# A change to a kernel

A Trainium2 kernel in raw Bass. Each change is traced through the code before it is run; then its result is given, and at the end why.

## The inputs

From the reference program:

~~~python
D_MODEL = 1024
BATCH = 1
SEQ = 512
DEPTH = 1
EPS = 1e-6
POOL_WINDOWS = (2, 4, 8, 16)
POOL_GROUPS = 4
POOL_WIDTH = D_MODEL // 2
POOL_GROUP_DIM = POOL_WIDTH // POOL_GROUPS
DN_HEADS = 8
DN_HEAD_DIM = 128
DN_WIDTH = DN_HEADS * DN_HEAD_DIM
CONV_WIDTH = 4
CHUNK = 64
PEER_HEADS = 8
N_KEYS = 128
N_EXPERTS = N_KEYS * N_KEYS
PEER_TOPK = 16
PEER_HALF = 128
PEER_QUERY_DIM = 2 * PEER_HALF
PEER_BLOCK = 64
SPLIT_POINTS = (
    POOL_WIDTH,
    POOL_WIDTH + 3 * DN_WIDTH,
    POOL_WIDTH + 4 * DN_WIDTH,
    POOL_WIDTH + 4 * DN_WIDTH + DN_HEADS,
    POOL_WIDTH + 4 * DN_WIDTH + 2 * DN_HEADS,
    POOL_WIDTH + 4 * DN_WIDTH + 2 * DN_HEADS + D_MODEL,
)
IN_COLS = POOL_WIDTH + 4 * DN_WIDTH + 2 * DN_HEADS + 2 * D_MODEL
HEAD_DIM = 64
NSA_HEADS = 8
NSA_KV_HEADS = 2
SWA_HEADS = 8
SWA_KV_HEADS = 2
CMP_BLOCK = 32
CMP_STRIDE = 16
CMP_HIDDEN = 256
SLC_BLOCK = 64
N_SELECT = 16
NSA_WINDOW = 512
SWA_WINDOW = 128
Q_BLOCK = 128
RMS_EPS = 1e-6
NEG = -1e30
def setup_inputs(seed=0):
    out = dict(first_inputs(seed))
    for name, value in second_inputs(seed + 1).items():
        if name != "x":
            out[name + "_2"] = value
    return out
def setup_inputs(seed=0):
    import zlib
    import numpy as np
    out = dict(_drawn_inputs(seed))
    spreads = {}
    factors = {'b_ada_2': 4.03, 'g_post_2': 2.67, 'pe_cmp_k_2': 64.0, 'pe_cmp_v_2': 8.0}
    for name, (base, spread) in spreads.items():
        noise = np.random.default_rng([zlib.crc32(name.encode()), seed]).standard_normal(out[name].shape)
        drawn = base * np.exp(spread * noise) if base else spread * noise
        out[name] = __import__('jax').numpy.asarray(drawn.astype(out[name].dtype))
    for name, factor in factors.items():
        out[name] = (out[name] * factor).astype(out[name].dtype)
    return out
~~~

## The kernel

This version passes the check below. Parts that the changes do not touch are left out, as marked.

~~~python
import numpy as np
import concourse.bass as bass
from concourse import mybir
from contextlib import ExitStack
D = 1024
S = 512
P = 128
KT = D // P
TT = S // P
HEADS = 8
HD = 128
TOPK = 16
RING = 8
EPS = 1e-6
EXPERTS_A = 128
GROUP = 4
BLOCK_T = 64
ND = 384
# ... lines 19 to 22 left out
AHEAD = 32
LOOKED = 128 - AHEAD
# ... lines 25 to 52 left out
class Steps:
    def __init__(self, sem, first, names):
        self.sem, self.at = sem, {}
        for name in first:
            self.at[0, name] = len(self.at) + 1
        for rnd in range(HEADS // 2):
            for name in names:
                if name[0] != "+":
                    self.at[rnd, name] = len(self.at) + 1
                elif rnd < HEADS // 2 - 1:
                    self.at[rnd + 1, name[1:]] = len(self.at) + 1
    def done(self, rnd, name):
        return self.at[rnd, name]
def program(nc, x_in, stream, params_in, consts_in, keys_in, out):
# ... lines 67 to 70 left out
    hidden_dram = nc.dram_tensor("hidden", [EXPERTS_A, P, ND], f32).ap()
    gate_dram = nc.dram_tensor("gate_matrix", [CD, P, EXPERTS_A, BLOCK_T], f32).ap()
    value_dram = nc.dram_tensor("look_values", [P * EXPERTS_A * P], f32).ap()
    first_values = value_dram[0:AHEAD * P * P].rearrange("(a p t) -> a p t", p=P, t=P)
    later_values = value_dram[AHEAD * P * P:].rearrange("(t e) -> t e", e=LOOKED * P)
    with ExitStack() as ctx:
        def sb(name, cols, dt=f32):
            return ctx.enter_context(nc.sbuf_tensor(name, [P, cols], dt))
        def sem(name):
            return ctx.enter_context(nc.semaphore(name))
# ... lines 81 to 90 left out
        ps = ctx.enter_context(nc.psum_tensor("ps", [P, 8, 512], f32))
# ... lines 92 to 99 left out
        def view(base, at, *dims):
            n = int(np.prod(dims))
            assert at + n <= base.shape[1], (at, dims)
            v = base[:, at:at + n]
# ... lines 104 to 114 left out
        class Region:
            def __init__(self, base, at=0):
                self.base, self.at = base, at
            def take(self, *dims):
                v = view(self.base, self.at, *dims)
                self.at += int(np.prod(dims))
                return v
# ... lines 122 to 133 left out
        SIDE = r1.at
# ... lines 135 to 138 left out
            def __init__(self, region):
                t = region.take
                self.sq, self.ed, self.et, self.df = t(2, S), t(TT, HD), t(TT, HD), t(TT, HD)
                self.lk, self.t, self.tt, self.vb = t(TT, HD), t(TT, HD), t(TT, HD), t(TT, HD)
                self.kt, self.state, self.r, self.vn = t(TT, HD), t(HD), t(HD), t(HD)
                self.rqk = t(2, 8)
                self.egl, self.edl, self.oss, self.ors = t(TT), t(TT), t(TT), t(TT)
                self.gu = self.sq[:, 0, :].rearrange("p (c t) -> p c t", c=TT)
                self.x = self.sq[:, 1, :].rearrange("p (c t) -> p c t", c=TT)
        slots = [Slot(Region(acts)), Slot(Region(work, SIDE))]
        ADA_ROWS = view(work, SIDE, 8 * P)
        IN_HI = -(-r1.at // 8) * 8
        r2 = Region(work)
        r2.take(2 * KT * S)
        QP = r2.take(4, S)
        PICK_AT = r2.at
        keys = r2.take(16, P)
        SC, SC2, CAND2 = r2.take(2, TT, P), r2.take(TT, P), r2.take(TT, 128)
        V1, I1 = r2.take(TT, 16, TOPK), r2.take(TT, 16, TOPK)
        BITS = r2.take(4, 512)
        assert r2.at == PICK_AT + 8192
        PICK = [nc.alloc_sbuf_tensor_at(f"pick_{z}", [P, TOPK * 512], mybir.dt.bfloat16, offset=work_at + 4 * (PICK_AT + 4096 * z))[:, :]
                .rearrange("p (j n) -> p j n", j=TOPK) for z in range(2)]
        CAND, I1F = r2.take(TT, 128), r2.take(TT, 16, TOPK)
        CAND_FLAT = CAND.rearrange("p c n -> p (c n)")
        TOP, POS, PF = r2.take(TT, 8, TOPK), r2.take(TT, 8, TOPK), r2.take(2, TT, 8, TOPK)
        GSUM = r2.take(TT, 8)
# ... lines 166 to 173 stand in the diff
            return view(t, 0, *dims)
        XH, XL = split_at("x_hi", work_at, 0, KT, S), split_at("x_lo", work_at, 4096, KT, S)
        DH, RING_LO = split_at("down_hi", work_at, 28672, 2, 1024), split_at("ring_lo", ring_at, 0, RING, 1024)
        r3 = Region(work, 8192)
        ONE_A, ONE_B = r3.take(16, P), r3.take(16, P)
        GB = r3.take(EXPERTS_A, BLOCK_T)
        SH, SL = split_at("look_hi", work_at, 12288, 2, GROUP, 1024), split_at("look_lo", work_at, 20480, 2, GROUP, 1024)
        W_NEXTQ = split_at("w_hi_q_next", work_at, PICK_AT + 6144, 1024)
        UH, UL = split_at("up_hi", work_at, 8192, 4, 1024), split_at("up_lo", work_at, 12288, 4, 1024)
        WH, WL = split_at("act_hi", work_at, 16384, 4, LD), split_at("act_lo", work_at, 16384 + 4 * LD, 4, LD)
        HD_IN = view(work, 18432, 2, GROUP, LD)
        GG = view(work, 26624, 2, CD, GROUP, BLOCK_T)
        ROW = view(work, 20480, ROWS, 1024)
        YTOK = (view(work, 25600, 1024), view(work, 6144, 1024))
        Y_BACK = view(work, 4096, TU, 1024)
        ROW_IDX, HID_IDX = (TR.take(2, P).bitcast(u32) for x in range(2))
        GATE_L, HID_L, W_L = TR.take(2, P), TR.take(P), TR.take(P)
        PF_FLAT = PF.rearrange("p z c h k -> p (z c h k)")
        SEL_L, TILE_L, TILE_Q = view(PF_FLAT, 0, 2, 2 * P), view(PF_FLAT, 4 * P, 2 * P), view(PF_FLAT, 6 * P, 2 * P).bitcast(u32)
        I1F_FLAT = I1F.rearrange("p c n j -> p (c n j)")
        LOOK_T, COL_L, COL_V, COL_W = view(I1F_FLAT, 0, 2 * P), *(view(I1F_FLAT, 2 * P + x, 1) for x in range(3))
        assert SIDE == 48 * S
        assert max(r2.at, r3.at) <= 28672 and TR.at <= 2 * KT * S
        X_LO = split_at("xn_lo", acts_at, KT * S, KT, S)
        W_NEXT1 = split_at("w_hi_1_next", work_at, 20 * S, 1024)
        X_HI1, W_HI1 = split_at("xn_hi_1", acts_at, 0, KT, S), split_at("w_hi_1", work_at, IN_HI, 2, 1024)
        XA_HI = nc.alloc_sbuf_tensor_at("pool_hi", [P, 4 * (16 + S)], mybir.dt.float32r, offset=work_at + 4 * SIDE)[:, :]\
# ... lines 201 to 209 left out
        W_NEXT2 = split_at("w_hi_2_next", work_at, r5.at + KT * S + 2048, 1024)
        X_HI2, W_HI2 = split_at("xn_hi_2", work_at, r5.at, KT, S), split_at("w_hi_2", work_at, r5.at + KT * S, 2, 1024)
        assert r5.at + KT * S + 3072 <= 31600
# ... lines 213 to 243 left out
        A_STEPS = ["ktok", "e", "eg", "lts"]
        V_STEPS = ["vb", "gu", "bkk", "diff", "l", "tt", "at", "t"]
        for l in range(1, LEVELS):
            T_STEPS += [f"x{l}", f"tx{l}"]
            A_STEPS += [f"x{l}"]
            V_STEPS += [f"u{l}"]
        T_ENDS, A_ENDS = [[], []], [[], []]
        for c in range(TT):
            V_STEPS += [f"r{c}"] * (c > 0) + [f"s{c}"] * (c < TT - 1) + [f"o{c}"]
            for p in range(2):
                T_ENDS[p] += [f"pq{c}"] * (c > 0) + [f"v{c}", f"os{c}"] + ["+sumsq"] * (c == p + 1)
                A_ENDS[p] += [f"vn{c}"] + ["+sq"] * (c == p)
        dT = [Steps(sem(f"delta_pe_{p}"), ["sumsq", "spread"], T_STEPS + T_ENDS[p] + ["+spread", "turn_o"]) for p in range(2)]
        dA = [Steps(sem(f"delta_act_{p}"), ["sq", "root"], A_STEPS + A_ENDS[p] + ["+root", "oroot"]) for p in range(2)]
        dV = [Steps(sem(f"delta_dve_{p}"), ["rd", "norm"], V_STEPS + ["+rd", "dg", "+norm", "fin"]) for p in range(2)]
        dG = [Steps(sem(f"delta_pool_{p}"), [], ["mask", "etm", "lk1", "kdec"] + [f"lk{l}" for l in range(2, LEVELS)])
              for p in range(2)]
        merged = sem("merged")
        sc_done, sc_ready, topk_done, cand_ready = (sem(n) for n in (
            "sc_done", "sc_ready", "topk_done", "cand_ready"))
        cand_used, picked, ident_half = sem("cand_used"), sem("picked"), sem("ident_half_ready")
        gd_ready, ge_ready, gate_ready = sem("gd_ready"), sem("ge_ready"), sem("gate_ready")
        turned, turned_read = sem("turned"), sem("turned_read")
        onehot_a, onehot_b, gated_a = sem("onehot_a"), sem("onehot_b"), sem("gated_a")
        ada_rows, ada_turned = sem("ada_rows"), sem("ada_turned")
        token_mm, gate_out = sem("token_mm"), sem("gate_out")
        gate_written = sem("gate_written")
        look_hi, look_lo, look_gelu = sem("look_hi"), sem("look_lo"), sem("look_gelu")
        look_stored = [sem(f"look_stored_{p}") for p in range(2)]
        gate_loaded = [sem(f"gate_loaded_{p}") for p in range(2)]
        gelu_done, w_done, y_done, acc_done = sem("gelu_done"), sem("w_done"), sem("y_done"), sem("acc_done")
        hidden_stored = [sem(f"hidden_stored_{p}") for p in range(2)]
        hidden_loaded = [sem(f"hidden_loaded_{p}") for p in range(2)]
        x_hi, x_lo, prod_done = (sem(n) for n in ("x_hi", "x_lo", "prod_done"))
        down_hi, down_lo, up_hi, up_lo = (sem(n) for n in ("down_hi", "down_lo", "up_hi", "up_lo"))
        ada_read = sem("ada_read")
        fill_free, gates_stored = sem("fill_free"), [sem(f"gates_stored_{b}") for b in range(2)]
        gates_loaded, gates_ready = [sem(f"gates_loaded_{t}") for t in range(8)], sem("gates_ready")
        index_ready, row_used, w_look = sem("index_ready"), sem("row_used"), sem("w_look")
        row_loaded = [sem(f"row_loaded_{b}") for b in range(ROWS)]
        value_loaded = [sem(f"value_loaded_{b}") for b in range(4)]
        w_hi = sem("w_hi")
        xn_hi, xn_lo = sem("xn_hi"), sem("xn_lo")
        tile_hi, tile_lo, ba_hi, ba_lo = sem("tile_hi"), sem("tile_lo"), sem("ba_hi"), sem("ba_lo")
        dup_done, xc_ready, cb_ready = sem("dup_done"), sem("xc_ready"), sem("cb_ready")
        v_ready, hid_ready, kv_done, kc_ready = sem("v_ready"), sem("hid_ready"), sem("kv_done"), sem("kc_ready")
        at_scored, at_scaled, at_exp, at_fac = sem("at_scored"), sem("at_scaled"), sem("at_exp"), sem("at_fac")
        at_read, at_weighted = sem("at_read"), sem("at_weighted")
        at_turned, at_copied, at_out, o_ready = sem("at_turned"), sem("at_copied"), sem("at_out"), sem("o_ready")
        dve_out, pool_out, out_written = sem("dve_out"), sem("pool_out"), sem("out_written")
        UNITS = [(kind, h) for h in range(8) for kind in ("cmp", "slc", "win")] + [("swa", h) for h in range(8)]
        def turns(kind):
            if kind == "cmp":
                return [(0, range(TT))]
            if kind == "swa":
                return [(k, range(k, min(k + 2, TT))) for k in range(TT)]
            return [(k, range(k, TT)) for k in range(TT)]
        OUT_UNITS = [u for u, (kind, h) in enumerate(UNITS) if h % 2 == 1 and kind in ("win", "swa")]
        CHUNKS = [0]
        for kind, _ in UNITS:
            CHUNKS.append(CHUNKS[-1] + len(turns(kind)))
        def score_at(kind, i):
            if kind == "cmp":
                return 0, i * NC_CMP
            if kind == "swa":
                return ((0, 0), (0, 128), (1, 0), (1, 256))[i]
            return ((1, 384), (2, 0), (1, 0), (0, 0))[i]
        def key_cols(kind, i):
            if kind == "cmp":
                return NC_CMP, 0
            if kind == "swa":
                return (2 * P, (i - 1) * P) if i else (P, 0)
            return (i + 1) * P, 0
        DOWN0, LOOK0, UP0 = STREAM["experts"], STREAM["experts"] + AHEAD, STREAM["experts"] + LOOKED + EXPERTS_A
        UP_PARTS = [(0, 0), (1, 0), (0, 1), (1, 1)]
        BACK_BANK = (0, 1, 6, 7, 2, 4, 3, 5)
        def up_bank(c, h):
            return 2 + 2 * c + h
        def down_seq(a):
            return DOWN0 + a if a < AHEAD else DOWN0 + LOOKED + a
        def stored_by(a):
            return 32 * (a // 2 + 1) if a < AHEAD else 16 * AHEAD // 2 + 16 * (a // 2 + 1)
        def looked_by(x):
            return max(0, min(P, (x - 4) * 142 // 100))
        def fill_seq(f):
            return STREAM["fill_0"] if f == 0 else STREAM["fill_1"] if f == 1 else STREAM["fill_2"] + f - 2
        def in2_seq(t):
            return STREAM["w_in_2"] + t if t < 25 else fill_seq(t - 25)
        def filled_in(u, places):
            return [4 + (3 * u + p) // KT for p in places if (3 * u + p) % KT == KT - 1]
        def nth(base, later):
            return base[0] if later is None else later * base[1] + base[0]
        def pair_side(v, level, side):
            return v.rearrange("p (a s n) -> p a s n", s=2, n=2 ** level)[:, :, side, :]
        IN_TILES, DN_TILES, Q_TILES, IN2_TILES, OUT_TILES = 56, 16, 16, 41, 16
        SPLIT_BEFORE = {STREAM["w_in"]: 0, STREAM["dn_up"]: IN_TILES, STREAM["query"]: IN_TILES + DN_TILES,
                        STREAM["w_in_2"]: IN_TILES + DN_TILES + Q_TILES,
                        STREAM["o_nsa"]: IN_TILES + DN_TILES + Q_TILES + IN2_TILES}
        def query_tile(t):
            return W_NEXTQ if t == 2 else DH[:, t % 2, :]
        SUM_BANK, FINAL_BANK = 7, 6
        SQ_MIX, SQ_FFN, SQ_MID, SQ_POST = (KT * x for x in range(4))
        SUM_MIX, SUM_FFN, SUM_MID, SUM_FINAL, SUM_POST = range(1, 6)
        X_IN, X_DELTA, X_MERGED, X_IN2, X_ATTN, X_MERGED2 = range(6)
        block = ctx.enter_context(nc.Block())
        @block.sync
        def _(sp):
            for q in range(4):
                sp.dma_start(view(acts, q * 2 * S, 2 * S), x_in[:, q * 2 * S:(q + 1) * 2 * S]).then_inc(x_part[q], 16)
            sp.wait_ge(x_part[3], 16)
            for s in range(RING):
                sp.dma_start(ring[:, s, :], stream[s, :, :]).then_inc(w_loaded[s], 16)
                if s == 2:
                    sp.dma_start(consts[:, 2 * P:], consts_in[:, 2 * P:]).then_inc(consts_loaded, 16)
            e0 = STREAM["experts"]
            na, nd = STREAM["ada"], STREAM["dn_up"]
            for a, b, at in ((RING, na, RING), (na, nd, na + 32), (nd, e0, na), (e0, e0 + RING, e0)):
                with sp.Fori(0, (b - a) // RING) as i:
                    for s in range(RING):
                        sp.wait_ge(tile_done, i * RING + (a - RING + s + 1))
                        sp.dma_start(ring[:, s, :], stream[ds(i * RING + (at + s), 1), :, :]
                                     .rearrange("o p n -> p (o n)")).then_inc(w_loaded[s], 16)
            def load_acts(g, par):
                sp.dma_start(HD_IN[:, par, :, :], hidden_dram[ds(g * GROUP, GROUP), :, 0:LD].rearrange("e p t -> p e t"))\
                    .then_inc(hidden_loaded[par], 16)
                sp.dma_start(GG[:, par, :, :, :].rearrange("p c e t -> p c (e t)"),
                             gate_dram[:, :, ds(g * GROUP, GROUP), :].rearrange("c p e t -> p c (e t)"))\
                    .then_inc(gate_loaded[par], 16)
# ... lines 372 to 381 stand in the diff
                             .rearrange("o p n -> p (o n)")).then_inc(w_loaded[a % RING], 16)
            for a in range(RING, AHEAD):
                sp.wait_ge(tile_done, down_seq(a - RING) + 1)
                load_down(a)
                store_hidden(a - RING)
            for t in range(RING):
                sp.wait_ge(tile_done, down_seq(AHEAD - RING + t) + 1)
                load_down(AHEAD + t)
                store_hidden(AHEAD - RING + t)
            with sp.Fori(0, LOOKED // RING - 1) as p:
                for s in range(RING):
                    sp.wait_ge(look_lo, p * RING + (s + 1))
                    load_down(AHEAD + RING + s, p)
            for s in range(RING):
                sp.wait_ge(look_lo, LOOKED - RING + s + 1)
                load_down(AHEAD + s)
            with sp.Fori(0, 11) as p:
                for a in range(AHEAD + RING, AHEAD + 2 * RING):
                    sp.wait_ge(tile_done, p * RING + (down_seq(a - RING) + 1))
                    load_down(a, p)
                    store_hidden(a - RING, p)
            for s in range(RING):
                sp.wait_ge(tile_done, down_seq(120 + s) + 1)
                sp.dma_start(ring[:, s, :], stream[e0 + 8 + s + (0 if s < 4 else 4), :, :]).then_inc(w_loaded[s], 16)
                store_hidden(120 + s)
                if s < 2:
                    sp.wait_ge(gate_written, 16 * CD)
                    for par in range(2):
                        sp.wait_ge(hidden_stored[par], stored_by(6 + par))
                    load_acts(s, s)
            for par in range(2):
                sp.wait_ge(hidden_stored[par], stored_by(126 + par))
            with sp.Fori(0, 14) as p:
                for s in range(RING):
                    sp.wait_ge(tile_done, p * RING + (UP0 + s + 1))
                    sp.dma_start(ring[:, s, :], stream[ds(p * 16 + (e0 + 24 + s + (0 if s < 4 else 4)), 1), :, :]
                                 .rearrange("o p n -> p (o n)")).then_inc(w_loaded[s], 16)
                    if s % GROUP == 1:
                        sp.wait_ge(w_done, p * RING + (4 if s < 4 else 8))
                        load_acts(p * 2 + (2 if s < 4 else 3), s // GROUP)
            for s in range(RING):
                sp.wait_ge(tile_done, UP0 + 112 + s + 1)
                sp.dma_start(ring[:, s, :], stream[e0 + 248 + s, :, :]).then_inc(w_loaded[s], 16)
                if s % GROUP == 1:
                    sp.wait_ge(w_done, 112 + (4 if s < 4 else 8))
                    load_acts(30 + s // GROUP, s // GROUP)
            def dram_of(n):
                n -= STREAM["w_in_2"]
                for at, count, dram in ((0, 16, 0), (16, 5, 32), (21, 4, 37), (25, 1, 16), (26, 4, 41), (30, 1, 17),
                                        (31, 4, 45), (35, 14, 18), (49, 16, 49)):
                    if at <= n < at + count:
                        return STREAM["experts"] + 2 * EXPERTS_A + dram + n - at
            fills = {fill_seq(f): f for f in range(16)}
            for n in range(STREAM["w_in_2"], N_STREAM):
                sp.wait_ge(tile_done, n - RING + 1)
                if n - RING == STREAM["o_nsa"]:
                    sp.wait_ge(at_out, len(UNITS))
                    for b in range(2):
                        sp.wait_ge(gates_stored[b], 16 * 8)
                    for t in range(8):
                        sp.dma_start(GT2[:, 2 * t:2 * t + 2, :], gates_dram[2 * t:2 * t + 2, :, :].rearrange("d p t -> p d t"))\
                            .then_inc(gates_loaded[t], 16)
                sp.dma_start(ring[:, n % RING, :], stream[dram_of(n), :, :]).then_inc(w_loaded[n % RING], 16)
# ... lines 445 to 456 left out
        def _(pool):
# ... lines 458 to 522 left out
                g_.tensor_tensor(XN[:, d, :], GT[:, d, :], GT[:, 8 + d, :], ALU.add).then_inc(merged, 1)
            add_squares(SQ1, norm_sq, SQ_FFN, norm_acc)
            for h in range(8):
                pool.wait_ge(topk_done, 2 * h + 2)
                if h:
                    pool.wait_ge(cand_used, 2 * h)
                a, b = V1[:, :, 2 * h, :], V1[:, :, 2 * h + 1, :]
                g_.tensor_tensor(CAND[:, :, 0:64].rearrange("p c (a b) -> p c a b", a=4),
                                 over(a[:, :, 0:4], 3, 16), over(b, 2, 4), ALU.add)
                g_.tensor_tensor(CAND[:, :, 64:112].rearrange("p c (a b) -> p c a b", a=12),
                                 over(a[:, :, 4:16], 3, 4), over(b[:, :, 0:4], 2, 12), ALU.add).then_inc(cand_ready, 1)
            up_rows = stream.rearrange("n p m -> (n p) m")
            values = (value_dram.rearrange("(n o) -> n o", o=1), hidden_dram.rearrange("a p (t o) -> (a p t) o", o=1))
            def look_value(m):
                if m % 16 == 0 and m >= 64:
                    pool.wait_ge(w_look, m // 16 - 3)
                second, col = divmod(m, P)
                pool.indirect_dma_start(HID_L[:, col:col + 1], None, values[second],
                                        bass.IndirectOffsetOnAxis(ap=HID_IDX[:, 1 - second, col:col + 1], axis=0))\
                    .then_inc(value_loaded[m // 16 % 4], 16)
            def look_row(n):
                if n >= ROWS:
                    pool.wait_ge(row_used, n - ROWS + 1)
                second, col = divmod(n, P)
                pool.indirect_dma_start(ROW[:, n % ROWS, :], None, up_rows,
                                        bass.IndirectOffsetOnAxis(ap=ROW_IDX[:, 1 - second, col:col + 1], axis=0))\
                    .then_inc(row_loaded[n % ROWS], 16)
            pool.wait_ge(index_ready, 1)
            pool.wait_ge(tile_done, LOOK0 + LOOKED)
            for n in range(ROWS):
                look_row(n)
            for par in range(2):
                pool.wait_ge(hidden_stored[par], stored_by(AHEAD - 2 + par))
                pool.wait_ge(look_stored[par], 16 * LOOKED // GROUP // 2)
            for m in range(24):
                look_value(m)
            asked = [ROWS, 24]
            def look_on(upto, end):
                while asked[0] < min(upto, end):
                    look_row(asked[0])
                    asked[0] += 1
                    if asked[1] < end:
                        look_value(asked[1])
                        asked[1] += 1
            look_on(P, P)
            for n in range(P, P + ROWS):
                look_row(n)
            for par in range(2):
                pool.wait_ge(hidden_stored[par], stored_by(126 + par))
            pool.wait_ge(w_look, P // 16)
            for m in range(P, P + 24):
                look_value(m)
            asked = [P + ROWS, P + 24]
            look_on(2 * P, 2 * P)
            add_squares(SQ1, final_sq, 0, final_acc)
            for m in range(108, 113):
                pool.wait_ge(bank_free[m % 4], m // 4 + 1)
            for g in range(2):
                src = KK[g * 64:(g + 1) * 64, :, :]
                pool.dma_start(XC[0:64, :, g, :], src[:, 0:2, :]).then_inc(xc_ready, 16)
                pool.dma_start(XC[64:128, :, g, 0:S - 1], src[:, 0:2, 1:S]).then_inc(xc_ready, 16)
            for g in range(2):
                src = KK[g * 64:(g + 1) * 64, :, :]
                for half in range(2):
                    pool.dma_start(KD[half * 64:(half + 1) * 64, :, g, :], src[:, 2:5, :]).then_inc(dup_done, 16)
            for u, (kind, h) in enumerate(UNITS):
                pool.wait_ge(at_fac, u + 1)
                for i in range(TT):
                    w, _ = key_cols(kind, i)
                    p_ = SS[:, u % 3, i, 0:w]
                    last = g_.tensor_tensor(p_, p_, fac[:, u % 3, i:i + 1].broadcast_to([P, w]), ALU.mult)
                last.then_inc(at_weighted, 1)
            for d in range(KT):
                pool.wait_ge(bank_free[(121 + d) % 4], (121 + d) // 4 + 1)
                g_.tensor_tensor(XN[:, d, :], GT2[:, d, :], GT2[:, 8 + d, :], ALU.add).then_inc(merged, 1)
            add_squares(SQ1, norm_sq, SQ_POST, norm_acc)
            pool.wait_ge(final_part, KT)
            pool.wait_ge(post_mul, 2)
            g_.tensor_tensor(XT[:, 1, :], XT[:, 1, :], ZZ[:, 1, :], ALU.add).then_inc(pool_out, 1)
            pool.wait_ge(dup_done, 64)
        @block.scalar
        def _(act):
# ... lines 605 to 609 left out
            def take(m, dst, func):
                return nc.scalar.activation(dst, ps[:, m % 4, :], func)
# ... lines 612 to 814 left out
                for q in {13: (0,), 14: (1, 2)}.get(t, ()):
                    query_high(q)
            act.dma_start(keys.rearrange("p a b -> p (a b)"), keys_in).then_inc(keys_loaded, 16)
            root(SUM_FFN, SUM_BANK, eps_norm)
            for k in range(KT):
                act.wait_ge(norm_part, KT + k + 1)
                nc.scalar.activation(XH[:, k, :], XN[:, k, :], ACT.Copy).then_inc(x_hi, 1)
            def high_down(a):
                act.wait_ge(w_loaded[a % RING], 16 * (down_seq(a) // RING + 1))
                act.wait_ge(tile_done, down_seq(a - 2) + 1)
                nc.scalar.activation(DH[:, a % 2, :], ring[:, a % RING, :], ACT.Copy).then_inc(down_hi, 1)
            for hz in range(17):
                if hz < 16:
                    act.wait_ge(tile_done, STREAM["query"] + hz + 1)
                    if hz >= 4:
                        act.wait_ge(sc_done, hz - 3)
                    take(76 + hz, QP[:, hz % 4, :], ACT.Copy).then_inc(bank_free[hz % 4], 1)
                    if 1 <= hz < 14:
                        query_high(hz + 2)
                    elif hz >= 14:
                        high_down(hz - 14)
                if hz:
                    q = hz - 1
                    act.wait_ge(sc_done, q + 1)
                    if q >= 2:
                        act.wait_ge(topk_done, q - 1)
                    nc.scalar.activation(SC[:, q % 2, :, :].rearrange("p c t -> p (c t)"), ps[:, 4 + q % 4, :],
                                         ACT.Copy).then_inc(sc_ready, 1)
# ... lines 843 to 852 stand in the diff
                if g >= 2:
                    act.wait_ge(tile_done, LOOK0 + GROUP * (g - 1))
                nc.scalar.activation(SH[:, g % 2, t % GROUP, :], ring[:, n % RING, :], ACT.Copy).then_inc(look_hi, 1)
            def look_gelu_of(g):
# ... lines 857 to 862 stand in the diff
                act.dma_start(later_values[:, g * 512:(g + 1) * 512], VE[:, g % 2, :]).then_inc(look_stored[g % 2], 16)
            def high_up(b, i=None):
                act.wait_ge(w_loaded[b % RING], nth((16 * ((UP0 + b) // RING + 1), 16), i))
                if b >= 4:
                    act.wait_ge(tile_done, nth((UP0 + b - 3, 8), i))
                nc.scalar.activation(UH[:, b % 4, :], ring[:, b % RING, :], ACT.Copy).then_inc(up_hi, 1)
            def high_act(b, i=None):
                act.wait_ge(prod_done, nth((b + 1, 8), i))
                nc.scalar.activation(WH[:, b % 4, :], HD_IN[:, b // GROUP % 2, b % GROUP, :], ACT.Copy).then_inc(w_hi, 1)
            for a in range(AHEAD):
                if a + 2 < AHEAD:
                    high_down(a + 2)
                gelu(a)
                if a == 18:
                    act.wait_ge(gd_ready, 1)
                    nc.scalar.activation(TOP.rearrange("p c h k -> p (c h k)"), view(CAND_FLAT, 0, 512), ACT.Exp)\
                        .then_inc(ge_ready, 1)
                for n, dst in enumerate((I1T, I2T, GTT)):
                    if a == (26, 26, 27)[n]:
                        act.wait_ge(turned, n + 1)
                        nc.scalar.activation(dst, ps[:, 4 + n, 0:LD], ACT.Copy).then_inc(turned_read, 1)
                if a >= AHEAD - GROUP:
                    if a == AHEAD - GROUP:
                        act.wait_ge(index_ready, 1)
                    look_high(a - AHEAD + GROUP)
            for t in range(GROUP, LOOKED):
                look_high(t)
                g = t // GROUP - 2
                if g >= 0 and t % GROUP == 0:
                    look_gelu_of(g)
                elif g >= 0 and t % GROUP == 1:
                    look_store(g)
            for a in (AHEAD, AHEAD + 1):
                high_down(a)
                g = LOOKED // GROUP - 2 + a % 2
# ... lines 898 to 918 left out
            for a in range(AHEAD, EXPERTS_A):
                x = a - AHEAD
# ... lines 921 to 1005 left out
            def exps(u):
                kind, h = UNITS[u]
                par = u % 3
                act.wait_ge(at_scaled, u + 1)
                if kind == "swa":
                    nc.scalar.activation(esink[:, par, :], nm[:, par, :], ACT.Exp, bias=param("sinks")[:, h:h + 1])
                for i in range(TT):
                    w, _ = key_cols(kind, i)
                    last = nc.scalar.activation(SS[:, par, i, 0:w], SS[:, par, i, 0:w], ACT.Exp,
                                                bias=nm[:, par, i:i + 1], scale=NSA_SCALE,
                                                accum_out=den[:, par, i:i + 1])
                last.then_inc(at_exp, 1)
            def copies(u):
                kind, h = UNITS[u]
                par = u % 2
                if u >= 2:
                    act.wait_ge(at_out, u - 1)
                for x, (kt, tiles) in enumerate(turns(kind)):
# ... lines 1024 to 1027 left out
                    nc.scalar.activation(PT[0:m, par, kt, a:b], ps[0:m, 4 + chunk % 2, a:b], ACT.Copy)\
# ... lines 1029 to 1079 left out
        def _(dve):
# ... lines 1081 to 1346 left out
            def look_low(t):
                dve.wait_ge(look_hi, t + 1)
                hi = SH[:, t // GROUP % 2, t % GROUP, :]
                v.tensor_tensor(SL[:, t // GROUP % 2, t % GROUP, :], ring[:, (LOOK0 + t) % RING, :], hi.bitcast(f32),
# ... lines 1351 to 1425 left out
            v.tensor_scalar(LOOK_T, SEL_L[:, 0, :], float(EXPERTS_A - GROUP), -float(GROUP), ALU.is_ge, ALU.mult)
# ... lines 1427 to 1430 left out
            link(v.scalar_tensor_tensor(TILE_L, TILE_Q, float(GROUP), LOOK_T, ALU.mult, ALU.add))
# ... lines 1432 to 1434 left out
            first_end, width = float(AHEAD * P), float(LOOKED * P)
# ... lines 1436 to 1438 left out
            link(v.tensor_scalar(LOOK_T[:, 0:P], TILE_L[:, 0:P], float(ND), float(LD), ALU.mult, ALU.add))
# ... lines 1440 to 1447 left out
            for t in range(LOOKED):
# ... lines 1449 to 1455 left out
            looks = [0]
            def look():
                n = looks[0]
                looks[0] += 1
# ... lines 1460 to 1478 left out
            low_down(AHEAD)
            low_down(AHEAD + 1)
            for a in range(AHEAD, 124):
                x = a - AHEAD
                if x + GATES_AHEAD < LD // 4:
                    one_hots(x + GATES_AHEAD)
                low_down(a + 2)
                while looks[0] < looked_by(x):
                    look()
            def product(b, i=None):
                g = b // GROUP
                if b % GROUP == 0:
                    dve.wait_ge(hidden_loaded[g % 2], nth((16 * (g // 2 + 1), 16), i))
                    dve.wait_ge(gate_loaded[g % 2], nth((16 * (g // 2 + 1), 16), i))
                h = HD_IN[:, g % 2, b % GROUP, :].rearrange("p (c t) -> p c t", t=BLOCK_T)
                v.tensor_tensor(h, h, GG[:, g % 2, :, b % GROUP, :], ALU.mult).then_inc(prod_done, 1)
            def low_up(b, i=None):
                dve.wait_ge(up_hi, nth((b + 1, 8), i))
                v.tensor_tensor(UL[:, b % 4, :], ring[:, b % RING, :], UH[:, b % 4, :].bitcast(f32), ALU.subtract)\
                    .then_inc(up_lo, 1)
            def low_act(b, i=None):
                dve.wait_ge(w_hi, nth((b + 1, 8), i))
                v.tensor_tensor(WL[:, b % 4, :], HD_IN[:, b // GROUP % 2, b % GROUP, :], WH[:, b % 4, :].bitcast(f32),
                                ALU.subtract).then_inc(w_done, 1)
            dve.wait_ge(gate_written, 16 * CD)
            for a in range(124, 128):
                if a + 2 < EXPERTS_A:
                    low_down(a + 2)
                for step in (product, low_up, low_act):
                    step(a - 124)
                while looks[0] < looked_by(a - AHEAD):
                    look()
# ... lines 1511 to 1519 stand in the diff
            n0 = STREAM["w_in_2"]
            for t in range(2):
                tile_low(n0, t, W_HI2)
            tile_low(n0, 2, W_HI2, None, W_NEXT2)
            def add_square(d):
                dve.wait_ge(norm_sq, SQ_MID + d + 1)
                return v.tensor_tensor(XN[:, d, :], XN[:, d, :], XN[:, d - 1, :], ALU.add)
            for d in range(KT):
                dve.wait_ge(y_done, d + 1)
                v.tensor_tensor(XT[:, d, :], XT[:, d, :], ps[:, BACK_BANK[d], :], ALU.add).then_inc(acc_done, 1)
                if 2 <= d < KT - 1:
                    link(add_square(d - 1))
                if d == KT - 2:
                    add_square(d).then_inc(norm_acc, 1)
            dve.wait_ge(acc_done, 8 + KT)
            rstd(SUM_MID)
            dve.wait_ge(norm_bc, SUM_MID)
            for k in range(KT + 1):
                if k < KT:
                    scaled(k, XT, XN, w_mid).then_inc(norm_part, 1)
                if k:
                    dve.wait_ge(xn_hi, 8 * X_IN2 + k)
                    v.scalar_tensor_tensor(X_LO[:, k - 1, :], XN[:, k - 1, :], mod[:, k - 1:k],
                                           X_HI2[:, k - 1, :].bitcast(f32), ALU.add, ALU.subtract).then_inc(xn_lo, 1)
            def fill_low(t):
                n = in2_seq(t)
                dve.wait_ge(tile_hi, SPLIT_BEFORE[n0] + t + 1)
# ... lines 1547 to 1566 left out
            def scale(u):
                kind, h = UNITS[u]
                par = u % 3
# ... lines 1570 to 1573 left out
                for i in range(TT):
# ... lines 1575 to 1582 left out
                    last = v.scalar_tensor_tensor(SS[:, par, i, 0:w], bias, slope, ps[:, bank, c0:c0 + w], ALU.mult, ALU.add)
                last.then_inc(at_read, 1)
                dve.wait_ge(at_read, u + 1)
                for i in range(TT):
                    w, _ = key_cols(kind, i)
                    last = v.tensor_reduce(mx[:, par, i:i + 1], SS[:, par, i, 0:w], AX.X, ALU.max)
                link(last)
                if kind == "swa":
                    link(v.tensor_scalar(mx[:, par, :], mx[:, par, :], NSA_SCALE, param("sinks")[:, h:h + 1],
                                         ALU.mult, ALU.max))
                    v.tensor_scalar(nm[:, par, :], mx[:, par, :], -1.0, None, ALU.mult).then_inc(at_scaled, 1)
                else:
                    v.tensor_scalar(nm[:, par, :], mx[:, par, :], -NSA_SCALE, None, ALU.mult).then_inc(at_scaled, 1)
            def factors(u):
                kind, h = UNITS[u]
                par = u % 3
                dve.wait_ge(at_exp, u + 1)
                if kind == "swa":
                    link(v.tensor_tensor(den[:, par, :], den[:, par, :], esink[:, par, :], ALU.add))
                    v.reciprocal(fac[:, par, :], den[:, par, :]).then_inc(at_fac, 1)
                    return
                link(v.reciprocal(fac[:, par, :], den[:, par, :]))
                b = ("cmp", "slc", "win").index(kind) * 8 + h
                if kind == "cmp":
                    link(v.tensor_tensor(fac[:, par, :], fac[:, par, :], const("seen"), ALU.mult))
                v.tensor_tensor(fac[:, par, :], fac[:, par, :], gn[:, :, b], ALU.mult).then_inc(at_fac, 1)
# ... lines 1609 to 1669 left out
        def _(pe):
# ... lines 1671 to 1931 left out
            def hidden(a, i=None):
                pe.wait_ge(down_lo, nth((a + 1, RING), i))
                if a >= 2:
                    pe.wait_ge(gelu_done, nth((a - 1, RING), i))
                cols = S if a < AHEAD else ND
                for k in range(KT):
                    ks = slice(k * P, (k + 1) * P)
                    last = three(ps[:, a % 2, 0:cols], DH[:, a % 2, ks], RING_LO[:, a % RING, ks], XH[:, k, 0:cols],
                                 XL[:, k, 0:cols], k == 0, k == KT - 1)
                last.then_inc(tile_done, 1)
            def look_values(g):
                pe.wait_ge(look_lo, GROUP * (g + 1))
                if g >= 2:
                    pe.wait_ge(look_gelu, g - 1)
                o = ps[:, 2 + g % 2, :].rearrange("p (e n) -> p e n", e=GROUP)
                for k in range(KT):
                    ks = slice(k * P, (k + 1) * P)
                    last = three(o, XH[:, k, ND:S], XL[:, k, ND:S], SH[:, g % 2, :, ks], SL[:, g % 2, :, ks], k == 0, k == KT - 1)
                last.then_inc(tile_done, GROUP)
# ... lines 1951 to 1973 left out
            for a in range(27, AHEAD):
                hidden(a)
            for g in range(LOOKED // GROUP):
                look_values(g)
            pe.wait_ge(turned_read, 3)
            with pe.Fori(0, LD // 4 // RING) as i:
                for x in range(RING):
                    hidden(AHEAD + x, i)
                    gate_tokens(x, i)
            with pe.Fori(0, (EXPERTS_A - AHEAD - LD // 4) // RING) as i:
                for a in range(AHEAD + LD // 4, AHEAD + LD // 4 + RING):
# ... lines 1985 to 1998 left out
            pe.wait_ge(look_gelu, LOOKED // GROUP)
# ... lines 2000 to 2006 left out
            def back(d):
                pe.wait_ge(turned_read, 3 + (TU if d < 4 else 2 * TU))
                if d == 0:
                    pe.wait_ge(gelu_done, EXPERTS_A)
# ... lines 2011 to 2119 left out
            def values(u):
                kind, h = UNITS[u]
                par, p0, t = u % 2, 64 * (h % 2), h // 2 + (4 if kind == "swa" else 0)
# ... lines 2123 to 2126 left out
                if kind == "cmp":
                    last = mm(o, VC[0:NC_CMP, h // 4, :], PT[0:NC_CMP, par, 0, :], True, False)
                elif kind == "swa":
                    for i in range(TT):
                        for kt in range(max(0, i - 1), i + 1):
                            v = VT[:, kt, 256 + (h // 4) * 64:256 + (h // 4 + 1) * 64]
                            last = mm(o[:, i * P:(i + 1) * P], v, PT[:, par, kt, i * P:(i + 1) * P],
                                      kt == max(0, i - 1), kt == i)
                else:
                    b = 0 if kind == "slc" else 128
                    for kt in range(TT):
                        v = VT[:, kt, b + (h // 4) * 64:b + (h // 4 + 1) * 64]
                        last = mm(o[:, kt * P:], v, PT[:, par, kt, kt * P:], False, kind == "win" and kt == TT - 1)
# ... lines 2140 to 2193 left out
def lay_out(inputs):
# ... lines 2195 to 2197 left out
    down = one["peer_down"].reshape(P, P, KT, P).transpose(0, 3, 2, 1).reshape(32, GROUP, P, 1024)
    up = one["peer_up"].reshape(32, GROUP, P, 1024)
# ... lines 2200 to 2250 left out
~~~

## The check

Each version is built for the chip and then run in the instruction-level simulator with its race detector on. The run must end, and the outputs must be finite and agree with the reference within bounds. A version can fail by a data race, a semaphore race, a deadlock, NaN or inf, wrong values, a read of memory that it has not written, or a refusal by the build. The simulator fills memory that was never written with NaN and refuses most reads of bytes that still belong to an earlier tile.

## Change 1, to the kernel above

~~~diff
--- before.py
+++ after.py
@@ -166,8 +166,8 @@
         IDENT_H = nc.alloc_sbuf_tensor_at("ident_half", [P, P], mybir.dt.bfloat16, offset=work_at + 4 * r2.at)[:, :]
         r2.take(64)
         TR = Region(acts, KT * S)
-        GE = TR.take(2, S)
-        VE = TR.take(2, S)
+        GE = TR.take(4, S)
+        VE = GE[:, 2:4, :]
         I1T, I2T, GTT = TR.take(LD), TR.take(LD), TR.take(LD)
         def split_at(name, base, at, *dims):
             t = nc.alloc_sbuf_tensor_at(name, [P, int(np.prod(dims))], mybir.dt.float32r, offset=base + 4 * at)
@@ -372,10 +372,10 @@
             def store_hidden(a, p=None):
                 sp.wait_ge(gelu_done, nth((a + 1, RING), p))
                 at = ds(a, 1) if p is None else ds(p * RING + a, 1)
-                sp.dma_start(hidden_dram[at, :, :].rearrange("o p t -> p (o t)"), GE[:, a % 2, 0:ND])\
+                sp.dma_start(hidden_dram[at, :, :].rearrange("o p t -> p (o t)"), GE[:, a % 4, 0:ND])\
                     .then_inc(hidden_stored[a % 2], 16)
                 if a < AHEAD:
-                    sp.dma_start(first_values[a, :, :], GE[:, a % 2, ND:S]).then_inc(hidden_stored[a % 2], 16)
+                    sp.dma_start(first_values[a, :, :], GE[:, a % 4, ND:S]).then_inc(hidden_stored[a % 2], 16)
             def load_down(a, p=None):
                 at = e0 + 2 * (a // RING) * RING + a % RING - (4 if a >= RING and a % RING < 4 else 0)
                 sp.dma_start(ring[:, a % RING, :], stream[ds(at if p is None else p * 16 + at, 1), :, :]
@@ -843,10 +843,12 @@
             nc.scalar.activation(zero_exp[:, 0:1], ea[:, 0:1], ACT.Copy).then_inc(gate_out, 4)
             def gelu(a):
                 act.wait_ge(tile_done, down_seq(a) + 1)
-                if a >= 2:
-                    act.wait_ge(hidden_stored[a % 2], stored_by(a - 2))
+                if a >= 4:
+                    act.wait_ge(hidden_stored[a % 2], stored_by(a - 4))
+                if AHEAD + 2 <= a < AHEAD + 4:
+                    act.wait_ge(look_stored[a % 2], 16 * LOOKED // GROUP // 2)
                 cols = S if a < AHEAD else ND
-                nc.scalar.activation(GE[:, a % 2, 0:cols], ps[:, a % 2, 0:cols], ACT.Gelu).then_inc(gelu_done, 1)
+                nc.scalar.activation(GE[:, a % 4, 0:cols], ps[:, a % 2, 0:cols], ACT.Gelu).then_inc(gelu_done, 1)
             def look_high(t):
                 g, n = t // GROUP, LOOK0 + t
                 act.wait_ge(w_loaded[n % RING], 16 * (n // RING + 1))
@@ -857,6 +859,8 @@
                 act.wait_ge(tile_done, LOOK0 + GROUP * (g + 1))
                 if g >= 2:
                     act.wait_ge(look_stored[g % 2], 16 * (g // 2))
+                else:
+                    act.wait_ge(hidden_stored[g], stored_by(AHEAD - 2 + g))
                 nc.scalar.activation(VE[:, g % 2, :], ps[:, 2 + g % 2, :], ACT.Gelu).then_inc(look_gelu, 1)
             def look_store(g):
                 act.wait_ge(look_gelu, g + 1)
@@ -1511,9 +1515,9 @@
             for b in range(4, 128):
                 for step in (product, low_up, low_act):
                     step(b)
-                if b >= 9 and looks[0] < 2 * P:
+                if b >= 14:
                     look()
-                    if b % 8 == 4 and looks[0] < 2 * P:
+                    if b % 8 == 4:
                         look()
             while looks[0] < 2 * P:
                 look()
~~~

### Trace

1. Hunks in order.
 - Buffers: `GE = TR.take(4, S)` and `VE = GE[:, 2:4, :]`; two 2×S takes become one 4×S take.
 - `store_hidden`: both DMAs read `GE[:, a % 4, ...]`; the semaphore stays `hidden_stored[a % 2]`.
 - `gelu(a)`: writes `GE[:, a % 4]` and waits for `stored_by(a - 4)` from a = 4; a = 34, 35 also wait on `look_stored`. PSUM bank `a % 2` is unchanged.
 - `look_gelu_of(g)`: for g = 0, 1 a wait on `hidden_stored[g]`.
 - Vector loop: `look()` starts at b = 14, and the guards on `looks[0]` go.

2. Space: 2·512 + 2·512 columns become 4·512, so I1T, I2T and GTT keep their places. `VE[:, g % 2, :]` is now GE slot 2 + g % 2, on the same bytes as the old VE. The ScalarE write and the DMA reads are of the same fp32 SBUF kind as before, which is legal.

3. Slot arithmetic. Is the slot right in the dynamic stores? `with sp.Fori(0, 11) as p` runs `store_hidden(a - RING, p)` for a − RING = 32..39, and the real expert is p·8 + a. Since 8 is a multiple of 4, `a % 4` agrees with the slot that `gelu` wrote. The closing stores 120..127 also agree. This holds.

4. VE over GE slots 2 and 3, going in. The last first-phase uses of those slots are a = 30 (slot 2) and a = 31 (slot 3). `look_gelu_of(0)` waits on `hidden_stored[0]` at `stored_by(30)` = 32·16 = 512, and g = 1 waits on `hidden_stored[1]` at `stored_by(31)` = 512. Those are the full totals: 16 experts per parity, two DMAs each, 16 per DMA. Nothing later on these semaphores can be in flight, because experts 32 and up are gelued after the look phase. Reuse by g ≥ 2 keeps `look_stored[g % 2]`. Closed by the added `else` branch.

5. VE over GE, coming out. Expert 34 is slot 2 and 35 is slot 3. They wait for `look_stored[a % 2]` at 16·96//4//2 = 192. There are 24 groups, so 12 stores per parity, 192 in all: a full total. Experts 32 and 33 use slots 0 and 1, last read by stores 28 and 29; their thresholds are below the 512 already waited for. That closes too.

6. Could the new look wait hang? Stores 30 and 31 are issued by SP at t = 6, 7 of `store_hidden(AHEAD - RING + t)`, after `tile_done` for experts 30 and 31 and `gelu_done` 31 and 32. ScalarE has issued those gelus before it reaches group 0 at t = 8 of its look loop. No circle shows.

7. Now the counting in `gelu(a)`. Formerly a ≥ 2 waited for `stored_by(a - 2)`, so before store a could be issued, every earlier store of that parity was known to be complete. One expert per parity was in flight, and its pair of DMAs was waited for as a whole. Does the new distance of four keep this?
 First trips: gelu(0), (1), (2) and (3) have no store wait; each needs only `tile_done`. SP does `store_hidden(0)`, which is two DMAs adding 16 each to `hidden_stored[0]`, then later `store_hidden(2)`, two more on the same semaphore. Between them SP waits only on `tile_done` and `gelu_done`, never on `hidden_stored`.
 gelu(4) then waits for `hidden_stored[0]` ≥ `stored_by(0)` = 32·1 = 32, in order to overwrite slot 0.

8. Can store 2 be issued before that wait is met? `store_hidden(2)` needs `gelu_done` ≥ 3. gelu(2) precedes gelu(4) on ScalarE and waits on no store. SP reaches it after `tile_done` for experts 1 and 2, which PE delivers without waiting on stores: `hidden(a)` waits `down_lo` and `gelu_done` a − 1. So stores 0 and 2 can both be open on `hidden_stored[0]`, with up to 64 increments and a wait at 32.

9. Does the SP queue order them? The Trainium skill's page on DMA says that completion is not FIFO per issuing engine, and that two DMAs in flight sharing one semaphore can pass a threshold with the later one's early engine completions; its rule is one semaphore per in-flight slot. Thus 16 from one store-0 DMA and 16 from a store-2 DMA can meet the 32 while the other read of slot 0 goes on. gelu(4) would then write slot 0 beneath that read. The wait can be met by different increments.

10. Middle trip: a = 20 waits `hidden_stored[0]` ≥ `stored_by(16)` = 288, while store 18 may be open to bring it to 320. Late trip: a = 126 waits `stored_by(122)`= 256 + 16·62 = 1248, with store 124 possibly open on the same parity. In the later phase one DMA per expert gives partial increments by SDMA engine, so the same mixing applies. The fault recurs through almost every trip. Could another wait on ScalarE close it? Between gelu(a − 2) and gelu(a) the printed first-phase loop has `high_down`, which waits on `w_loaded` and `tile_done`: the loads it waits for are issued before store a − 4, and `tile_done` comes from PE, so neither shows that store's completion. For a = 4, nothing else printed orders it.

11. The other waiters: the Pool waits at `stored_by(AHEAD - 2 + par)` may in principle overlap later stores, but ScalarE's look wait at 512 came before stores 32 and up, so only full totals count there. The SP waits at `stored_by(6 + par)` and `stored_by(126 + par)`: in the s = 0 turn, after `store_hidden(120)`, the threshold 32·4 = 128 lies far below what is complete. The 126/127 waits are full totals.

12. The last hunk. `looked_by(95)` = min(128, 91·142//100 = 129) = 128, so `looks[0]` is 128 entering the loop at b = 4. From b = 14 to 127 there are 114 looks, and b % 8 == 4 gives 20, 28, ..., 124, 14 more. 128 + 128 = 256 = 2P, so the dropped guards never matter and the trailing while does nothing. The later start delays Pool's `row_used` waits. The body of `look` is left out in part; nothing printed turns the delay into a loop.

13. Weighing: aliasing, slot numbers and counts hold. The parity semaphore was kept at two while the buffer depth went to four, so two stores share one counter under an intermediate wait, from gelu(4) onward. That is structural and independent of timing for a detector that asks which increments can meet a wait. The slot overwrite of step 9 is its consequence, a data race that would rank second. The forecast is a semaphore race on `hidden_stored`.

Verdict before the run: it fails with a semaphore race (chance of passing: 7 in 100).

### Result

The version failed with a semaphore race.

~~~text
SemaphoreRace: Activation (I-4790) waits for semaphore $188 hidden_stored_0 >= 32, which can be met by SP (I-390) (incremented it to 16), SP (I-391) (incremented it to 32) and also by SP (I-400) (incremented it to 48), SP (I-401) (incremented it to 64): on hardware the wait may pass after either.
~~~

## Trying a fix

Steps 7 to 9 found it: I-390 and I-391 are store 0, I-400 and I-401 store 2, all on `hidden_stored_0`, $188, under `gelu(4)`'s wait for 32. SP must wait for store a − 2 before issuing store a; four slots and ScalarE's distance stay.

~~~diff
--- before.py
+++ after.py
@@ -372,4 +372,6 @@
             def store_hidden(a, p=None):
                 sp.wait_ge(gelu_done, nth((a + 1, RING), p))
+                if a >= 2:
+                    sp.wait_ge(hidden_stored[a % 2], nth((stored_by(a - 2), 64), p))
                 at = ds(a, 1) if p is None else ds(p * RING + a, 1)
                 sp.dma_start(hidden_dram[at, :, :].rearrange("o p t -> p (o t)"), GE[:, a % 4, 0:ND])\
~~~

Store a's increments now follow all those counted by `stored_by(a - 2)`, so ScalarE's threshold for a − 4 has one meaning. In the dynamic loop a = 32 starts at 512 and each pass adds four stores per parity, 64. No semaphore is added. SP may wait longer before later loads, but its new wait needs only DMAs already issued, so no circle is expected. The delayed `look()` calls, partly left out, are the remaining risk. Chance of passing: 88 in 100.

The patched version passed the check.

The run confirms that the added SP wait removes the shared-count ambiguity; the patched version was not run on a chip. The patch cures the fault but adds more order than needed: stores a − 2 and a use different slots, yet can no longer overlap, and SP's following loads and stores queue behind the wait. Four slots and ScalarE's distance of four stay. The later start of `look()` passed only together with the rest.

## Why change 1 failed

The deciding rule comes from the Trainium skill's DMA page: two DMAs in flight that share a semaphore can fill an earlier threshold between them, so it gives each in-flight slot its own.

Before the change, `stored_by(a - 2)` in `gelu(a)` protected these lines: store 2 could not be issued until store 0 had completed.

A chip could be harmed: gelu(4) could overwrite `GE` slot 0 while store 0 is still reading it (not run).

The trace in hindsight. The forecast of the trace was right, and steps 7 to 9 decided it. The split of increments that step 9 gives as its example does not hold: these DMAs span 128 partitions and so use all 16 engines, and an engine's increment lands only after its earlier writes. All 16 increments of a store-2 DMA would therefore mean that store 0 has completed. The danger is a partial mix: for example, eight engines that have finished all four DMAs add 32 while the other eight may still be reading slot 0.

The failing run settles the first-phase wait at 32. The later waits of step 10 (288, 1248) and the data race that step 13 ranks second were not shown by it. In the patched version the same SP wait covers all of them: store a is issued only once store a − 2 and those before it on that parity have completed.

Step 12 rests partly on the left-out body of `look`. The failing run says nothing of it; the patched version passed with the later start in place.

To carry over. When a buffer that DMAs drain is deepened and the reuse wait moves back to match, check that each in-flight slot has its own completion semaphore, or that the next store on the same one is issued only after the earlier store has completed or the reuse wait has passed; otherwise a later store's increments can meet an earlier store's threshold.
